# A change to a kernel

A Trainium2 kernel in raw Bass. Each change is traced through the code before it is run; then its result is given, and at the end why.

## The inputs

From the reference program:

~~~python
D_MODEL = 1024
BATCH = 1
SEQ = 512
DEPTH = 1
N_HEADS = 8
HEAD_DIM = 64
ATTN_WIDTH = N_HEADS * HEAD_DIM
KV_LATENT = 128
IDX_HEADS = 4
IDX_DIM = 32
TOPK_MAX = 256
Q_BLOCK = 128
ATTN_SCALE = HEAD_DIM ** -0.5
IDX_W_SCALE = (IDX_HEADS ** -0.5) * (IDX_DIM ** -0.5)
POOL_WINDOWS = (2, 4, 8, 16)
POOL_GROUPS = 4
POOL_GROUP_DIM = 128
POOL_WIDTH = POOL_GROUPS * POOL_GROUP_DIM
N_EXPERTS = 32
TOP_K = 4
D_FF = D_MODEL // 2
MOE_BLOCK = 512
SWIGLU_LIMIT = 7.0
SWIGLU_ALPHA = 1.702
RMS_EPS = 1e-6
COL_WIDTHS = (ATTN_WIDTH, KV_LATENT, IDX_HEADS * IDX_DIM, IDX_DIM, IDX_HEADS, POOL_WIDTH, D_MODEL, D_MODEL)
IN_WIDTH = sum(COL_WIDTHS)
SPLIT_OFFSETS = tuple(int(v) for v in np.cumsum(COL_WIDTHS)[:-1])
kernel_name = 'hybrid_dsa_pool_moe_adaln'
_drawn_inputs = setup_inputs
def setup_inputs(seed: int = 0) -> dict:
    key = jax.random.key(seed)
    ks = jax.random.split(key, 24)
    f32 = jnp.float32
    nrm = lambda k, shp, s: jax.random.normal(k, shp, f32) * s
    D = D_MODEL
    return {
        'x': nrm(ks[0], (BATCH, SEQ, D), 1.0),
        'c': nrm(ks[1], (BATCH, D), 1.0),
        'norm1_g': 1.0 + nrm(ks[2], (DEPTH, D), 0.05),
        'norm2_g': 1.0 + nrm(ks[3], (DEPTH, D), 0.05),
        'w_ada': nrm(ks[4], (DEPTH, D, 6 * D), 0.5 * D ** -0.5),
        'b_ada': nrm(ks[5], (DEPTH, 6 * D), 0.02),
        'w_in': nrm(ks[6], (DEPTH, D, IN_WIDTH), D ** -0.5),
        'kv_norm_g': 1.0 + nrm(ks[7], (DEPTH, KV_LATENT), 0.05),
        'w_uk': nrm(ks[8], (DEPTH, KV_LATENT, N_HEADS, HEAD_DIM), HEAD_DIM ** -0.5),
        'w_uv': nrm(ks[9], (DEPTH, KV_LATENT, N_HEADS, HEAD_DIM), KV_LATENT ** -0.5),
        'w_pool': nrm(ks[10], (DEPTH, POOL_GROUPS, POOL_GROUP_DIM, POOL_GROUP_DIM), POOL_GROUP_DIM ** -0.5),
        'pool_scale': 1.0 + nrm(ks[11], (DEPTH, POOL_WIDTH), 0.1),
        'w_a_up': nrm(ks[12], (DEPTH, ATTN_WIDTH, D), ATTN_WIDTH ** -0.5),
        'w_b_up': nrm(ks[13], (DEPTH, POOL_WIDTH, D), POOL_WIDTH ** -0.5),
        'w_out': nrm(ks[14], (DEPTH, D, D), D ** -0.5),
        'w_router': nrm(ks[15], (DEPTH, D, N_EXPERTS), D ** -0.5),
        'b_router': nrm(ks[16], (DEPTH, N_EXPERTS), 0.01),
        'w_gu': nrm(ks[17], (DEPTH, N_EXPERTS, D, 2 * D_FF), D ** -0.5),
        'b_gu': nrm(ks[18], (DEPTH, N_EXPERTS, 2 * D_FF), 0.02),
        'w_down': nrm(ks[19], (DEPTH, N_EXPERTS, D_FF, D), D_FF ** -0.5),
        'b_down': nrm(ks[20], (DEPTH, N_EXPERTS, D), 0.02),
        'final_g': 1.0 + nrm(ks[21], (D,), 0.05),
    }
def setup_inputs(seed=0):
    import zlib
    import numpy as np
    out = dict(_drawn_inputs(seed))
    spreads = {}
    factors = {'norm1_g': 2.991,
     'kv_norm_g': 4.879,
     'b_router': 11.006,
     'b_gu': 8.0,
     'b_down': 23.288,
     'norm2_g': 2.769}
    for name, (base, spread) in spreads.items():
        noise = np.random.default_rng([zlib.crc32(name.encode()), seed]).standard_normal(out[name].shape)
        drawn = base * np.exp(spread * noise) if base else spread * noise
        out[name] = __import__('jax').numpy.asarray(drawn.astype(out[name].dtype))
    for name, factor in factors.items():
        out[name] = (out[name] * factor).astype(out[name].dtype)
    return out
~~~

## The kernel

This version passes the check below. Parts that the changes do not touch are left out, as marked.

~~~python
import math
from contextlib import ExitStack
import concourse.bass as bass
from concourse import mybir
from concourse.alu_op_type import AluOpType as ALU
F32 = mybir.dt.float32
BF16 = mybir.dt.bfloat16
F32R = mybir.dt.float32r
U32 = mybir.dt.uint32
ACT = mybir.ActivationFunctionType
AX = mybir.AxisListType
P = 128
# ... lines 13 to 23 left out
NE, TOPK, DFF = 32, 4, 512
# ... lines 25 to 45 left out
def trunk(nc, x, c, norm1_g, norm2_g, w_ada, b_ada, w_in, kv_norm_g, w_uk, w_uv, w_pool, pool_scale,
# ... lines 47 to 49 left out
    with ctx:
# ... lines 51 to 94 left out
        idx = sb("idx", [P, NE], U32)
# ... lines 96 to 194 left out
        before = [None if n < FR else max(m for m in range(n) if slot_of[m] == slot_of[n])
                  for n in range(len(PIECES))]
# ... lines 197 to 281 left out
        iug_ok, ius_ok, wc_ok = sem("iug_ok"), sem("ius_ok"), sem("wc_ok")
        pool_steps, dve_steps = sem("pool_steps"), sem("dve_steps")
        up_ok, prod_ok = sem("up_ok"), sem("prod_ok")
        mask_ok, oh_ok, oh_used, idx_ok = sem("mask_ok"), sem("oh_ok"), sem("oh_used"), sem("idx_ok")
        b3_ok = sem("b3_ok")
        act_chain, dve_chain, pool_chain = sem("act_chain"), sem("dve_chain"), sem("pool_chain")
# ... lines 288 to 360 left out
        def _(sp):
# ... lines 362 to 428 left out
            with sp.If(most > slots):
                with sp.Fori(0, OVER) as r:
                    with sp.Fori(0, NE) as e:
# ... lines 432 to 444 left out
        def _(pool):
# ... lines 446 to 514 left out
                                                 src[:, PAD - span:PAD - span + T], ALU.add))
                    src, span, n = dst, 2 * span, n + 1
                link(nc.gpsimd.tensor_tensor(dT[:, g, 0:PAD], src[:, PAD:2 * PAD], icnt[:, g, :], ALU.mult))
                link(nc.gpsimd.tensor_scalar(dT[:, g, PAD:T], src[:, 2 * PAD:PAD + T], 1.0 / w, 0.0,
                                             ALU.mult, ALU.add))
                nc.gpsimd.tensor_tensor(dT[:, g, :], dT[:, g, :], apad[:, g, PAD:PAD + T],
                                        ALU.subtract).then_inc(d_ok, 1)
            pool.wait_ge(select_ok, 1)
            pool.wait_ge(job_done, number["z", PG - 1] + 1)
            for half in range(2):
                pool.dma_start(ada_half[half],
                               b_ada[0, 2 * D:6 * D].rearrange("(r a n) -> r a n", r=4, a=2)[:, half, :]
                               ).then_inc(brow_in, 16)
            for n in range(block_no["gb", 2], block_no["ga", 0]):
                block_low(n)
            pool.wait_ge(job_done, number["V", C - 1] + 1)
            for part in range(3):
                pool.dma_start(braw[part * NE:(part + 1) * NE, :], b_gu[0]).then_inc(bg_in, 16)
            pool.wait_ge(bg_in, 48)
            link(nc.gpsimd.tensor_scalar(braw[:, DFF:2 * DFF], braw[:, DFF:2 * DFF], 1.0, 0.0, ALU.add, ALU.add))
            link(nc.gpsimd.tensor_copy(b3, braw))
            link(nc.gpsimd.tensor_tensor(bres, braw, b3, ALU.subtract))
            nc.gpsimd.tensor_copy(b3[NE:2 * NE, :], bres[NE:2 * NE, :])
            link(nc.gpsimd.tensor_copy(b3[2 * NE:3 * NE, :], bres[2 * NE:3 * NE, :]))
            link(nc.gpsimd.tensor_tensor(braw[2 * NE:3 * NE, :], bres[2 * NE:3 * NE, :],
                                         b3[2 * NE:3 * NE, :], ALU.subtract))
            nc.gpsimd.tensor_copy(b3[2 * NE:3 * NE, :], braw[2 * NE:3 * NE, :]).then_inc(b3_ok, 1)
            pool.wait_ge(b3_ok, 1)
            pool.wait_ge(zo_lo_ok, 1)
            pool.wait_ge(by_vec, emptied[number["row", 11]])
            for half in range(2):
                pool.dma_start(ada_dram.rearrange("r (a n) -> r a n", a=2)[:, half, :],
                               ada_half[half]).then_inc(row_out, 16)
            pool.wait_ge(row_out, 32)
            pool.dma_start(g1b, spread(ada_dram[0])).then_inc(rows_in, 16)
            pool.dma_start(sh2b, spread(ada_dram[1])).then_inc(rows_in, 16)
            pool.dma_start(A2b, spread(ada_dram[2])).then_inc(rows_in, 16)
            pool.dma_start(n2b, spread(norm2_g[0])).then_inc(rows_in, 16)
            pool.wait_ge(job_done, number["A", KD - 1] + 1)
            link(nc.gpsimd.memset(XG[:, :, :], 0.0))
            for ch in range(C):
                pool.wait_ge(h2_ok, ch + 1)
                pool.dma_start(rows(h2_dram)[:, ch, 0:D], h2[:, ch, :]).then_inc(h2_out, 16)
                pool.wait_ge(by_vec, emptied[number["out", 2 * ch + 1]])
                pool.dma_start(rows(y_dram)[:, ch, :], X[:, ch, :]).then_inc(y_begun, 16)
            pool.wait_ge(ss3_ok, C)
            pool.dma_start(g2b, spread(ada_dram[3])).then_inc(g2_in, 16)
            pool.wait_ge(wt_ok, 1)
            pool.dma_start(rows(h2_dram)[:, :, D:HX], wts[:, :, :]).then_inc(wt_out, 16)
            last_row = pool.to_reg(T - 1)
            def gather(b, done):
                pool.indirect_dma_start(out=XG[0:slots, b, :], out_offset=None, in_=h2_dram,
                                        in_offset=bass.IndirectOffsetOnAxis(ap=iug[0:slots, b:b + 1], axis=0),
                                        bounds_check=last_row, oob_is_err=False).then_inc(done, 16)
            def scatter(b, which, done):
                pool.indirect_dma_start(out=y_dram, in_=Y[0:slots, b, :], in_offset=None,
                                        out_offset=bass.IndirectOffsetOnAxis(ap=which, axis=0),
                                        bounds_check=last_row, oob_is_err=False,
                                        compute_op=ALU.add).then_inc(done, 16)
            pool.wait_ge(h2_out, 16 * C)
            pool.wait_ge(wt_out, 16)
            pool.wait_ge(idx_ok, 1)
            for b in range(2):
                link(nc.gpsimd.tensor_copy(iug[:, b:b + 1], idx[:, b:b + 1]))
                gather(b, xg_in[b])
            pool.wait_ge(y_begun, 16 * C)
            def wait_apart(s_, value):
                pool.wait_ge(s_, value)
                pool.sem_inc(pool_steps, 1)
            def gather_ahead(e, b):
                wait_apart(wc_ok, e + 1)
                nc.gpsimd.tensor_copy(iug[:, b:b + 1], idx[:, bass.ds(e + 2, 1)]).then_inc(iug_ok, 1)
                wait_apart(iug_ok, e + 1)
                gather(b, xg_in[b])
            def add_rows(e, b, first=False):
                if not first:
                    wait_apart(y_added, e * 16)
                nc.gpsimd.tensor_copy(ius[:, b:b + 1], idx[:, bass.ds(e, 1)]).then_inc(ius_ok, 1)
                pool.wait_ge(ius_ok, e + 1)
                wait_apart(y_ok, e + 1)
# ... lines 595 to 606 stand in the diff
            most = pool.value_load(cmaxi[0:1, 0:1], min_val=0, max_val=T)
            with pool.If(most > slots):
                pool.wait_ge(y_ok, NE)
                pool.sem_inc(ov_go, 1)
                with pool.Fori(0, OVER) as r:
                    with pool.Fori(0, NE) as e:
                        n = r * NE + e
                        wait_apart(ov_idx, n + 1)
                        gather(0, ov_xg)
                        wait_apart(ov_y, n + 1)
                        scatter(0, iug[0:slots, 0:1], ov_add)
                        pool.wait_ge(ov_add, n * 16 + 16)
                        pool.sem_inc(ov_go, 1)
            pool.sem_inc(moe_done, 1)
        @block.scalar
        def _(act):
            chain = [0]
            def link(ins):
                chain[0] += 1
                ins.then_inc(act_chain, 1)
                act.wait_ge(act_chain, chain[0])
            def job(kind, i=0):
                act.wait_ge(job_done, number[kind, i] + 1)
                return bank(kind, i)
            act.wait_ge(c_in, 16)
            nc.scalar.activation(cnd[:, 1, :], cnd[:, 0, :], ACT.Tanh, scale=0.5).then_inc(th_c, 1)
            act.wait_ge(x_in, 16)
            act.wait_ge(consts, 1)
            for ch in range(C):
                link(nc.scalar.activation(xn[:, ch, :], X[:, ch, :], ACT.Square, accum_out=ss[:, ch:ch + 1]))
            nc.scalar.activation(ss, ss, ACT.Sqrt, scale=1.0 / D, bias=eps).then_inc(ss_ok, 1)
            act.wait_ge(rstd_ok, 1)
            for ch in range(C):
                nc.scalar.activation(xn[:, ch, :], X[:, ch, :], ACT.Copy,
                                     scale=rstd[:, ch:ch + 1]).then_inc(xn_ok, 1)
            for i in range(8):
                ch, half = i // 2, i % 2
                nc.scalar.activation(hT[:, 4 * half:4 * half + 4, ch * P:(ch + 1) * P],
                                     job("xT", i).rearrange("p (k t) -> p k t", k=4), ACT.Copy).then_inc(by_act, 1)
            def ada_copy(j):
                nc.scalar.activation(acc[j], job("ada", j), ACT.Copy).then_inc(by_act, 1)
            for j in range(4):
                ada_copy(j)
            act.wait_ge(xn_ok, C)
            act.wait_ge(hT_ok, KD)
            for k in range(KD):
                last = nc.scalar.activation(h_hi[:, k, :], hT[:, k, :], ACT.Copy)
            last.then_inc(h_hi_ok, 1)
            def block_high(n):
                if n >= len(BLOCKS):
                    return
                front_came(act, BLOCKS[n][0], BLOCKS[n][1] // 4)
                buffer_free(act, BLOCKS[n])
                nc.scalar.activation(wb_hl[:, buffer_of(BLOCKS[n]), 0, :, :], block_w(n), ACT.Copy).then_inc(b_hi_ok, 1)
            act.wait_ge(job_done, number["ada", 3] + 1)
            block_high(block_no["q", 0])
            block_high(block_no["q", 1])
            for ch in range(C):
                link(nc.scalar.activation(ckv[:, ch, :], job("tok", ch)[:, 0:LAT], ACT.Square,
                                          accum_out=ss2[:, ch:ch + 1]))
                nc.scalar.activation(ss2[:, ch:ch + 1], ss2[:, ch:ch + 1], ACT.Sqrt, scale=1.0 / LAT,
                                     bias=eps).then_inc(ss2_ok, 1)
            nc.scalar.activation(ukT[:, :, :].rearrange("p a l -> p (a l)"), job("uk"), ACT.Copy).then_inc(by_act, 1)
            for ch in range(C):
                nc.scalar.activation(T3[:, :, ch * P:(ch + 1) * P],
                                     job("tr", ch)[:, 0:3 * P].rearrange("p (a t) -> p a t", a=3),
                                     ACT.Copy).then_inc(by_act, 1)
            relus = [0]
            def index_chunk(ch):
                n = P * (ch + 1)
                for h in range(IH):
                    src = job("idx", 4 * ch + h)
                    if relus[0] >= 2:
                        act.wait_ge(relu_used, relus[0] - 1)
                    nc.scalar.activation(relu[:, relus[0] % 2, 0:n], src[:, 0:n], ACT.Relu).then_inc(by_act, 1)
                    relus[0] += 1
            def up_high(kind, m):
                front_came(act, "wb" if kind == "B" else "wa")
                buffer_free(act, (kind, m))
                nc.scalar.activation(wb_hl[:, buffer_of((kind, m)), 0, 0:PG, :], up_w_block(kind, m),
# ... lines 687 to 832 left out
            with act.If(most > slots):
                with act.Fori(0, OVER) as r:
                    with act.Fori(0, NE) as e:
# ... lines 836 to 852 left out
        def _(dve):
# ... lines 854 to 1107 left out
            token_rows(bank("ix", 0), 0, OHE).then_inc(idx_ok, 1)
            dve.wait_ge(oh_used, 2)
            token_rows(bank("ix", 1), OHE, OHE).then_inc(idx_ok, 1)
# ... lines 1111 to 1141 left out
            token_rows(bank("ix", 1)[:, 3 * OHE:], 2 * OHE, NE - 2 * OHE).then_inc(idx_ok, 1)
# ... lines 1143 to 1159 left out
            with dve.If(most > slots):
                with dve.Fori(0, OVER) as r:
# ... lines 1162 to 1164 left out
                    with dve.Fori(0, NE) as e:
# ... lines 1166 to 1199 left out
        def _(pe):
# ... lines 1201 to 1478 left out
            def places(g):
                pe.wait_ge(oh_ok, g + 1)
                if g == 2:
                    pe.wait_ge(idx_ok, 2)
# ... lines 1483 to 1538 left out
            with pe.If(most > slots):
                with pe.Fori(0, OVER) as r:
                    with pe.Fori(0, NE) as e:
# ... lines 1542 to 1585 left out
~~~

## The check

Each version is built for the chip and then run in the instruction-level simulator with its race detector on. The run must end, and the outputs must be finite and agree with the reference within bounds. A version can fail by a data race, a semaphore race, a deadlock, NaN or inf, wrong values, a read of memory that it has not written, or a refusal by the build. The simulator fills memory that was never written with NaN and refuses most reads of bytes that still belong to an earlier tile.

## Change 1, to the kernel above

~~~diff
--- before.py
+++ after.py
@@ -595,12 +595,22 @@
                 scatter(b, ius[0:slots, b:b + 1], y_added)
             gather_ahead(0, 0)
             gather_ahead(1, 1)
+            pool.wait_ge(idx_ok, 2)
+            gather_ahead(2, 0)
             add_rows(0, 0, first=True)
-            with pool.Fori(1, NE // 2 - 1) as i:
-                gather_ahead(i * 2, 0)
+            gather_ahead(3, 1)
+            add_rows(1, 1)
+            gather_ahead(4, 0)
+            add_rows(2, 0)
+            pool.wait_ge(idx_ok, 3)
+            with pool.Fori(2, NE // 2 - 2) as i:
+                gather_ahead(i * 2 + 1, 1)
                 add_rows(i * 2 - 1, 1)
-                gather_ahead(i * 2 + 1, 1)
+                gather_ahead(i * 2 + 2, 0)
                 add_rows(i * 2, 0)
+            gather_ahead(NE - 3, 1)
+            add_rows(NE - 5, 1)
+            add_rows(NE - 4, 0)
             add_rows(NE - 3, 1)
             add_rows(NE - 2, 0)
             pool.wait_ge(y_added, 16 * (NE - 1))
~~~

### Trace

1. Hunk by line, no judgement.
- Added `pool.wait_ge(idx_ok, 2)` after `gather_ahead(1, 1)`: a Pool wait on a DVE-incremented semaphore.
- `gather_ahead(2, 0)` moves ahead of `add_rows(0, 0, first=True)`; it touches iug column 0, idx column 4, XG[:,0], wc_ok, iug_ok, xg_in[0].
- `gather_ahead(3, 1)`, `add_rows(1, 1)`, `gather_ahead(4, 0)`, `add_rows(2, 0)` are peeled: iug, ius, Y, y_ok, y_added.
- Added `pool.wait_ge(idx_ok, 3)` before the loop.
- Loop bounds go from `Fori(1, NE // 2 - 1)` to `Fori(2, NE // 2 - 2)`, with new indices and buffers.
- Tail gains `gather_ahead(NE - 3, 1)`, `add_rows(NE - 5, 1)`, `add_rows(NE - 4, 0)`.

2. Does every expert still get one gather and one add? With NE = 32 the loop runs i = 2..13.
- Before the loop: gathers 0, 1, 2, 3, 4; adds 0, 1, 2.
- i=2: gather 5, add 3, gather 6, add 4. i=3: gather 7, add 5, gather 8, add 6.
- i=8: gather 17, add 15, gather 18, add 16.
- i=13: gather 27, add 25, gather 28, add 26.
- Tail: gather 29, add 27, add 28, add 29, add 30.

Gathers are 0..29 (idx columns 2..31) and adds are 0..30, each once and ascending. The old sequence gave the same sets: gathers 0, 1, 2..29 and adds 0, 1..28, 29, 30. `pool.wait_ge(y_added, 16 * (NE - 1))` expects 31 scatters of 16, which is 496, and gets it.

3. Are buffer parities right? Gather e uses b = e mod 2: 2→0, 3→1, 4→0, `i * 2 + 1`→1, `i * 2 + 2`→0, 29→1. Adds: 1→1, 2→0, `i * 2 - 1`→1, `i * 2`→0, 27→1, 28→0, 29→1, 30→0. All match the old pairing.

4. Do the step semaphores count correctly? iug_ok rises by one per gather_ahead, and gather e waits for e + 1: gather 5 is the sixth call and waits for 6; gather 29 is the thirtieth and waits for 30. ius_ok likewise: add 3 is the fourth and waits for 4, and add 30 waits for 31. Only Pool is seen incrementing them. No count drifts.

5. Can `nc.gpsimd.tensor_copy(iug[:, b:b + 1], ...)` overwrite indices that an earlier gather still reads? Gather_ahead(2,0) overwrites column 0, which gather_ahead(0,0) used to fetch expert 2. It first passes `wait_apart(wc_ok, e + 1)`, here wc_ok ≥ 3, signalled for expert 2, whose rows came through that gather. The increment itself is in a left-out part. The same guard alone already protects gathers 0 and 1, which precede every add in both versions, so it did not lean on a y_ok wait there. For steady trips the old code also had y_ok ≥ e - 1 before gather e, and now has y_ok ≥ e - 2. Both concern experts older than e, the occupant of XG[:,b], so the removed wait does not cover that occupant.

6. Can ius or the scatters collide? Add 1 waits for `y_added` ≥ 16, add 2 for 32, add 3 for 48. So each scatter has fully landed before the next is issued. This satisfies the Trainium skill's DMA page: an accumulating DMA must wait for the earlier one's semaphore, since queue order does not order the writes, and only the full 16 means landed. Moving gathers between scatters changes nothing there: a gather reads h2_dram and writes XG, while the scatter reads Y and writes y_dram. xg_in[b] also has one gather at a time, because the next same-b gather waits for wc_ok of the previous one's expert.

7. Are the idx columns written before the earlier reads? DVE writes `0, OHE`, then `OHE, OHE`, then `2 * OHE, NE - 2 * OHE`, each with an idx_ok increment. OHE's value is left out. Old gather 2 came behind y_ok ≥ 1, and a transitive order to the second write may have run through that. New gather 2 (column 4) has an explicit idx_ok ≥ 2. Column 6, read by gather 4, lies below `2 * OHE` whenever OHE ≥ 4. From gather 5 (column 7) on, idx_ok ≥ 3 covers everything.

Could OHE be below 4? Gathers 0 and 1 read columns 2 and 3 after only idx_ok ≥ 1 and wc_ok, in both versions; that suggests at least 4 but does not prove it. The printed lines show no late read.

8. Is the idx_ok wait a semaphore race? The increments shown are three `token_rows(...).then_inc(idx_ok, 1)` in DVE program order, and PE also waits for 2. Between the first and the second stands `dve.wait_ge(oh_used, 2)`; before the third, PE's `places(2)` waits for idx_ok ≥ 2. A threshold of 2 or 3 can be met only after the corresponding writes.

9. Can the idx_ok waits deadlock? For idx_ok ≥ 2, DVE needs oh_used ≥ 2, and the visible code between the first and second increments asks nothing of Pool. For idx_ok ≥ 3, lines 1111 to 1141 stand between and are left out; they may hold early expert work. By then Pool has issued gathers for experts 0..6 and scatters 0..2, so Pool supplies input through expert 6. Nothing printed makes the third write need more than that.

10. Can moving gather e ahead of add e - 2 close a cycle? Gather 2 waits for wc_ok ≥ 3; add 0, which frees Y[:,0], now comes after it. If expert 2's wc_ok came only after its Y write, and that write waits for y_added ≥ 16, Pool would stop for ever. Old gather 2 came after add 0, so the old order would have tolerated that.

The incrementing lines are left out. The role visible here is release of XG[:,b] for refilling; that belongs at the start of an expert, after its rows and weight column have been taken from XG, while Y belongs at the end.

If the incrementing engine must first finish expert e - 1's Y, that needs scatter e - 3: for gather 3 this is add 0, for gather 4 add 1, for gather 5 add 2, for gather 29 add 26. All are issued earlier in the new order, so that weaker dependency is met.

11. Does add e then get y_ok? Add 0 waits for y_ok ≥ 1, a result of expert 0 that depends on no later Pool work. Add 1 needs expert 1, and Y[:,1] is fresh. Add 2 needs Y[:,0] back from scatter 0, already issued. In the tail, add 30 needs expert 30, fetched by gather 28. No cycle here.

12. Operands and the overflow block: the copies, waits and gathers have the same form as before, with register expressions `i * 2 + 2 + 2` reaching column 30 at i=13, and the constant 31 at gather 29. idx has 32 columns. wait_apart adds to pool_steps the same total number of times; no printed line waits on it. The overflow gather into XG[:,0] still waits for ov_idx after y_ok ≥ NE.

13. Weighing: coverage, parity and counts close. The riskiest new access is gather_ahead(2, 0)'s early read of idx column 4, closed by `pool.wait_ge(idx_ok, 2)`. The main residual is a hang if wc_ok of expert e follows its Y write, which no printed line shows. An idx race through a small OHE ranks behind it. The forecast is that the version passes.

Verdict before the run: it passes the check (chance of passing: 71 in 100).

### Result

The version passed the check. It also gave the right result on a Trainium2 chip.

## Why change 1 passed

A near version failed with a data race:

~~~text
RaceCondition: Single-core race (core 0)
WRITE(idx) without proper synchronization with prior op READ(idx) which is Pool instruction #140, but this WRITE is only synchronized with Pool instructions through #130.
Prior Instruction I-837 :  PL TensorCopy out=[dt.uint32@iug_set:[[2, 128], [1, 1]]] in=[dt.uint32@idx_set:R[Pool_tmp_842][[32, 128], [1, 1]]]  update:S[iug_ok]++1
Current Instruction I-2851 : DVE TensorTensor wait:S[dve_chain]>=179 out=[dt.uint32@idx_set+8:[[32, 128], [1, 24]]] in=[dt.float32@ixa_set+8:[[64, 128], [1, 24]], dt.float32@ixa_set+40:[[64, 128], [1, 24]]] op=AluOpType.add  update:S[idx_ok]++1
  Fi
~~~

From that version to this one:

~~~diff
--- before.py
+++ after.py
@@ -596,7 +596,13 @@
             gather_ahead(0, 0)
             gather_ahead(1, 1)
+            pool.wait_ge(idx_ok, 2)
             gather_ahead(2, 0)
             add_rows(0, 0, first=True)
-            with pool.Fori(1, NE // 2 - 2) as i:
+            gather_ahead(3, 1)
+            add_rows(1, 1)
+            gather_ahead(4, 0)
+            add_rows(2, 0)
+            pool.wait_ge(idx_ok, 3)
+            with pool.Fori(2, NE // 2 - 2) as i:
                 gather_ahead(i * 2 + 1, 1)
                 add_rows(i * 2 - 1, 1)
~~~

The weak place is reading `idx` before DVE has filled it. `gather_ahead` copies `idx[:, bass.ds(e + 2, 1)]`, and from gather 2 on it now runs one add earlier, so gather e has passed one `y_ok` count fewer than in the old kernel.

The message gives the layout. The third write is `idx_set+8` over 24 columns, columns 8 to 31, so `2 * OHE` is 8 and OHE is 4. The first write covers columns 0 to 3, the second 4 to 7.

In the near version neither new `idx_ok` wait stood there. DVE's write was unordered with a Pool TensorCopy that reads `idx` at a register-held column, likely the copy in the `Fori` loop; which trip the message does not say.

Now `pool.wait_ge(idx_ok, 2)` precedes gathers 2 to 4, which read columns 4 to 6, all from the second write. `pool.wait_ge(idx_ok, 3)` precedes the loop, so every register-held read follows the third write. The rule comes from the code and the message: the reader must be ordered after the write that fills its columns, here by a wait for the count of that write.

In the old kernel no such wait is printed; likely the extra `y_ok` wait gave the order through left-out lines.

The trace in hindsight. The forecast was right. Step 7 decided it: it matched the columns read to the three writes and to `idx_ok` 2 and 3. Step 7's open value of OHE is settled by the near version's message: offset 8 and 24 columns give 4, so column 6 belongs to the second write. Steps 9 and 10 rested on left-out lines, the code before the third `idx_ok` and the place of the `wc_ok` increment; the passing run ends, so neither hang occurs there. Step 5 also leaned on the unseen `wc_ok` increment. Steps 2, 4 and 12 recount correctly: gathers 0 to 29, adds 0 to 30, last column 31.

To carry over. When index gathers are moved ahead of adds, list which piecewise write fills each column read, and check that the read is still ordered after that write, here by a wait for its count, after the incidental waits have moved behind it.
